# A change to a kernel

A Trainium2 kernel in Tile. Each change is traced through the code before it is run; then its result is given, and at the end why.

## The inputs

From the reference program:

~~~python
D_MODEL = 1024
BATCH = 1
SEQ = 256
DEPTH = 2
GRID_W = 64
CTX_LEN = 256
RWKV_HEADS = 8
RWKV_HEAD_DIM = 64
RWKV_WIDTH = RWKV_HEADS * RWKV_HEAD_DIM
DECAY_LORA = 64
AAA_LORA = 64
GN_EPS = 64e-5
NA_HEADS = 8
NA_HEAD_DIM = 64
NA_WIDTH = NA_HEADS * NA_HEAD_DIM
NA_WIN_R = 8
NA_WIN_C = 16
DIFF_HEADS = 4
DIFF_QK_DIM = 64
DIFF_V_DIM = 2 * DIFF_QK_DIM
DIFF_WIDTH = DIFF_HEADS * DIFF_V_DIM
Q_BLOCK = 128
ROPE_THETA = 10000.0
SUBLN_EPS = 1e-5
N_BRANCH = 3
BRANCH_WIDTH = 512
RMS_EPS = 1e-6
NEG_INF = -1e30
RWKV_SHIFT_WIDTH = 3 * RWKV_WIDTH + 2 * DECAY_LORA + 2 * AAA_LORA
DIFF_QKV_WIDTH = 2 * (DIFF_HEADS * 2 * DIFF_QK_DIM) + DIFF_WIDTH
IN_SIZES = (RWKV_SHIFT_WIDTH, RWKV_WIDTH,
            3 * NA_WIDTH, NA_WIDTH,
            DIFF_QKV_WIDTH, DIFF_WIDTH,
            N_BRANCH * D_MODEL)
D_IN = sum(IN_SIZES)
kernel_name = "hybrid_rwkv7_natten_diffattn_parallel_block"
_drawn_inputs = setup_inputs
def setup_inputs(seed: int = 0) -> dict:
    key = jax.random.key(seed)
    ks = jax.random.split(key, 26)
    f32 = jnp.float32
    D, L = D_MODEL, DEPTH
    nrm = lambda k, shape, s: jax.random.normal(k, shape, f32) * s
    return {
        "x": nrm(ks[0], (BATCH, SEQ, D), 1.0),
        "c": nrm(ks[1], (BATCH, D), 1.0),
        "ctx": nrm(ks[2], (BATCH, CTX_LEN, D), 1.0),
        "c_ctx": nrm(ks[3], (D,), 1.0),
        "w_mod": nrm(ks[4], (L, D, 3 * D), 0.5 * D ** -0.5),
        "b_mod": nrm(ks[5], (L, 3 * D), 0.02),
        "g_pre": 1.0 + nrm(ks[6], (L, D), 0.05),
        "g_post": 1.0 + nrm(ks[7], (L, D), 0.05),
        "w_in": nrm(ks[8], (L, D, D_IN), D ** -0.5),
        "shift_mu": jax.random.uniform(ks[9], (L, 2, RWKV_SHIFT_WIDTH), f32, 0.0, 0.5),
        "k_k": 0.85 + nrm(ks[10], (L, RWKV_WIDTH), 0.05),
        "k_a": 1.0 + nrm(ks[11], (L, RWKV_WIDTH), 0.05),
        "r_k": nrm(ks[12], (L, RWKV_HEADS, RWKV_HEAD_DIM), 0.1),
        "w0": jax.random.uniform(ks[13], (L, 2, RWKV_WIDTH), f32, -6.0, -1.0),
        "w_up": nrm(ks[14], (L, 2, DECAY_LORA, RWKV_WIDTH), 0.1),
        "a0": nrm(ks[15], (L, 2, RWKV_WIDTH), 0.1),
        "a_up": nrm(ks[16], (L, 2, AAA_LORA, RWKV_WIDTH), 0.5 * AAA_LORA ** -0.5),
        "ln_x_g": 1.0 + nrm(ks[17], (L, RWKV_WIDTH), 0.05),
        "ln_x_b": nrm(ks[18], (L, RWKV_WIDTH), 0.02),
        "rpb": nrm(ks[19], (L, NA_HEADS, 2 * NA_WIN_R - 1, 2 * NA_WIN_C - 1), 0.1),
        "lam_q": nrm(ks[20], (L, 2, DIFF_QK_DIM), 0.1),
        "lam_k": nrm(ks[21], (L, 2, DIFF_QK_DIM), 0.1),
        "diff_subln": 1.0 + nrm(ks[22], (L, DIFF_V_DIM), 0.05),
        "w_branch": nrm(ks[23], (L, N_BRANCH, BRANCH_WIDTH, D), BRANCH_WIDTH ** -0.5),
        "w_out": nrm(ks[24], (L, D, D), D ** -0.5),
    }
def setup_inputs(seed=0):
    import zlib
    import numpy as np
    out = dict(_drawn_inputs(seed))
    spreads = {}
    factors = {'g_post': 2.711,
     'a0': 4.408,
     'ln_x_g': 3.565,
     'ln_x_b': 8.0,
     'rpb': 41.576,
     'lam_k': 4.978,
     'diff_subln': 5.38}
    for name, (base, spread) in spreads.items():
        noise = np.random.default_rng([zlib.crc32(name.encode()), seed]).standard_normal(out[name].shape)
        drawn = base * np.exp(spread * noise) if base else spread * noise
        out[name] = __import__('jax').numpy.asarray(drawn.astype(out[name].dtype))
    for name, factor in factors.items():
        out[name] = (out[name] * factor).astype(out[name].dtype)
    return out
~~~

## The kernel

This version passes the check below. Parts that the changes do not touch are left out, as marked.

~~~python
import math
from contextlib import ExitStack
import numpy as np
import concourse.bass as bass
import concourse.tile as tile
from concourse import mybir
from concourse._compat import with_exitstack
F32 = mybir.dt.float32
F32R = mybir.dt.float32r
I32 = mybir.dt.int32
AF = mybir.ActivationFunctionType
ALU = mybir.AluOpType
AX = mybir.AxisListType
PSUM = bass.MemoryType.PSUM
DRAM = bass.MemoryType.DRAM
L = 2
NX = 256
T = 512
# ... lines 19 to 44 left out
    same = p[:, None] // 64 == p[None] // 64
# ... lines 46 to 67 left out
def _layout(x, c, ctx, c_ctx, w_mod, b_mod, g_pre, g_post, w_in, shift_mu, k_k, k_a, r_k,
# ... lines 69 to 97 left out
    cs = np.clip(ci - 8, 0, 48)
    ok = (ci[None] >= cs[:, None]) & (ci[None] < cs[:, None] + 16)
# ... lines 100 to 102 left out
    g = A(rpb)[:, :, dr[:, None, :, None], dc[None, :, None, :]]
    g = np.where(ok[None, None, None, :, None, :], g, np.float32(NEG))
    out["nb"] = g.reshape(L, 4, 2, 2, 128, 256).transpose(0, 3, 1, 4, 2, 5)
    out["cst"] = _constants()
    return {k: np.ascontiguousarray(v, dtype=np.float32) for k, v in out.items()}
NSLOT = 49
class K:
    def __init__(self, tc, io, out, dbg=None):
# ... lines 111 to 116 stand in the diff
    def small(self, w, dt=F32):
        self.n += 1
        return self.smp.tile([128, w], dt, tag=f"s{w}", name=f"s{self.n}")
    def ps(self, tag, shape=(128, 512)):
        self.n += 1
# ... lines 122 to 127 stand in the diff
        return self.nc.vector.tensor_reduce(out=out, in_=in_, axis=AX.X, op=op, **kw)
    def vtr(self, out, in_):
        return self.nc.vector.transpose(out=out, in_=in_)
    def tt(self, out, a, b, op, eng=None):
        return (eng or self.nc.vector).tensor_tensor(out=out, in0=a, in1=b, op=op)
    def ts(self, out, a, s1, s2=None, op0=ALU.mult, op1=None, eng=None):
        kw = dict(op1=op1) if op1 is not None else {}
        return (eng or self.nc.vector).tensor_scalar(out=out, in0=a, scalar1=s1, scalar2=s2, op0=op0, **kw)
    def stt(self, out, a, s, b, op0, op1):
        return self.nc.vector.scalar_tensor_tensor(out=out, in0=a, scalar=s, in1=b, op0=op0, op1=op1)
    def mm(self, out, lhsT, rhs, start=True, stop=True):
        return self.nc.tensor.matmul(out, lhsT=lhsT, rhs=rhs, start=start, stop=stop)
    def tr(self, out, in_):
        k = in_.shape[0]
        return self.nc.tensor.transpose(out, in_, self.ident[0:k, 0:k])
    def copyp(self, out, in_):
        return self.nc.gpsimd.tensor_scalar(out=out, in0=in_, scalar1=1.0, scalar2=None, op0=ALU.mult)
    def rsqrt(self, v, n, scale, eps, op=ALU.add, rows=128):
        a, y, t = self.small(n), self.small(n), self.small(n)
        self.ts(a, v, scale, eps, ALU.mult, op)
        self.ts(y.bitcast(I32), a.bitcast(I32), -0.5, float(0x5F3759DF), ALU.mult, ALU.add)
        self.ts(a, a, -0.5)
        for _ in range(3):
            self.tt(t, y, y, ALU.mult)
            self.tt(t, t, a, ALU.mult)
            self.stt(y, t, 1.5, y, ALU.add, ALU.mult)
        return y
# ... lines 155 to 161 stand in the diff
        h = self.wh.tile([128, 1024], F32R, tag="wh", name=f"wh{self.n}")
        lo = self.wh.tile([128, 1024], F32R, tag="wl", name=f"wl{self.n}")
        self.act(h, w)
        self.tt(lo, w, h.bitcast(F32), ALU.subtract)
        return (h.rearrange("p (a b) -> p a b", a=4), lo.rearrange("p (a b) -> p a b", a=4))
    def split_act(self, src, dhi, dlo, scale=None):
        if scale is None:
            self.act(dhi, src)
            self.tt(dlo, src, dhi.bitcast(F32), ALU.subtract)
        else:
            self.act(dhi, src, scale=scale)
            self.stt(dlo, src, scale, dhi.bitcast(F32), ALU.mult, ALU.subtract)
    def mm3(self, out, lh, rh, start, stop):
        self.mm(out, lh[0], rh[0], start, False)
        self.mm(out, lh[0], rh[1], False, False)
        self.mm(out, lh[1], rh[0], False, stop)
    def z_pair(self, l, c, c0, n):
        wi = self.io["wi"]
        p = [self.ps("z", (128, n)) for _ in range(2)]
        for kh in range(2):
            w = self.split(wi[l, c, kh])
            for j in range(2):
                for k in range(4):
# ... lines 185 to 190 stand in the diff
        p = [self.ps("z", (128, 2, 256)) for _ in range(2)]
        for kh in range(2):
            w = self.split(wi[l, c, kh])
            for t in range(4):
                for k in range(4):
# ... lines 196 to 201 stand in the diff
            else:
                self.cp(dst[t][:, off:off + 256], p[t // 2][:, t % 2, :])
    def params(self, l):
# ... lines 205 to 216 stand in the diff
        self.tt(d[:, 0:14], P["mup"], P["mun"], ALU.add)
        self.ts(d[:, 0:14], d[:, 0:14], -1.0, 1.0, ALU.mult, ALU.add)
        P["kkh"] = d[:, 14:18]
        self.ts(P["kkh"], P["kk"], 0.5)
        P["ka2"] = d[:, 18:22]
        self.ts(P["ka2"], P["ka"], 0.5)
        P["ka1"] = d[:, 22:26]
        self.ts(P["ka1"], P["ka"], -0.5, 1.0, ALU.mult, ALU.add)
        P["a0h"] = d[:, 26:34]
        self.ts(P["a0h"], P["a0"], 0.5)
        li = 0.8 - 0.6 * math.exp(-0.3 * l)
        P["sub"] = d[:, 34:35]
        self.ts(P["sub"], P["subln"], 1.0 - li)
        lam = P["lam"]
        pr = self.slot((128, 2, 64))
        self.tt(pr, lam[:, 0:128].rearrange("p (a b) -> p a b", a=2),
                lam[:, 128:256].rearrange("p (a b) -> p a b", a=2), ALU.mult)
        e = d[:, 36:38]
        self.red(e, pr, ALU.add)
        self.act(e, e, AF.Exp)
        P["nlam"] = d[:, 38:39]
        self.tt(P["nlam"], d[:, 37:38], d[:, 36:37], ALU.subtract)
        self.ts(P["nlam"], P["nlam"], -li, None, ALU.add)
        return P
    def cvec(self):
# ... lines 242 to 269 stand in the diff
        for s in range(2):
# ... lines 271 to 279 stand in the diff
        for half in range(2):
            p = self.ps("b", (128, 2, 256))
            for j in range(2):
                r = 32 * (2 * half + j) + s
                self.mm(p[:, j, :], self.ident[:, r:r + 1].to_broadcast([128, 128]), P["gt"])
            self.act(G[half], p.rearrange("p a b -> p (a b)"))
        return G
    def pre(self, P, xs):
        hi = [self.slot(dt=F32R) for _ in range(8)]
        lo = [self.slot(dt=F32R) for _ in range(8)]
        ss = self.small(8)
# ... lines 291 to 305 left out
        for k in range(8):
# ... lines 307 to 310 left out
            for s in range(2):
                c = slice(256 * s, 256 * s + 256)
                self.ts(h[:, c], p[:, c], P["A"][:, s, k:k + 1], P["B"][:, s, k:k + 1], ALU.mult, ALU.add)
            self.split_act(h, hi[k], lo[k])
        self.h = (hi, lo)
    def shift(self, P, ps, j, n):
        o = self.slot((128, n))
        self.act(o, ps, AF.Copy, scale=P["mu1"][:, j:j + 1])
        o3, p3 = (a.rearrange("p (s t) -> p s t", t=256) for a in (o, ps))
# ... lines 320 to 346 stand in the diff
            for hf in range(2):
                p = self.ps("b", (128, 2, 256))
                for t in range(2):
                    tt = 2 * hf + t
                    self.mm(p[:, t, :], tw[d][:, 128 * tt:128 * tt + 128], P["wup"][:, d, 256 * g:256 * g + 256])
                o = self.slot((128, 2, 256))
                self.act(o, p, AF.Tanh, scale=0.5)
                self.ts(o, o, 1.0, None, ALU.add)
                r.append(o)
            lw.append(r)
        ssp = self.ps("b", (128, 2, 4, 2))
        for j in range(2):
            i = 2 * g + j
            sq = self.slot()
            self.act(sq, kS[j], AF.Square, scale=P["kk"][:, i:i + 1])
# ... lines 362 to 365 left out
        kkh = []
        for j in range(2):
            i = 2 * g + j
            o = self.slot()
            self.act(o, kS[j], AF.Copy, scale=P["kkh"][:, i:i + 1])
            p = self.ps("b")
            for t in range(4):
                b = self.slot((128, 2, 64))
                self.cp(b, rn[:, j, t].to_broadcast([128, 2, 64]))
# ... lines 375 to 385 stand in the diff
        nc = self.nc
        AR, BK, bv = [], [], []
        base = 256 if sg == 0 else 0
        sl = slice(base, base + 256)
        self.n += 1
        PC = self.par.tile([128, 4, 4], F32, tag="PC", bufs=2, name=f"PC{self.n}")
        for j in range(2):
            i = 2 * g + j
            La = self.ps("b", (128, 2, 256))
            for d in range(2):
                tri = self.trif if d == 0 else self.trib
                for t in range(2):
                    self.mm(La[:, d, 128 * t:128 * t + 128],
                            lw[d][1 - sg][:, t, 128 * j:128 * j + 128], tri)
            Pi = self.pi.tile([128, 2, 4, 65], F32, tag="pi", name=f"pi{self.n}_{j}")
# ... lines 401 to 407 stand in the diff
            for d in range(2):
                for q in range(2):
                    e = Pi[64 * q:64 * q + 64, d, :, 64 * (1 - d)]
                    self.cp(PC[64 * d:64 * d + 64, :, 2 * j + q], e if d == 0 else e[:, ::-1])
            th = self.slot((128, 2, 256))
            for d in range(2):
                p = self.ps("b", (128, 256))
                self.mm(p, P["aup"][64 * d:64 * d + 64, 128 * i:128 * i + 128],
# ... lines 416 to 435 left out
            AR.append(ar)
            BK.append(bk)
            if wy:
                k0 = kd[:, 0, :]
                self.tt(k0, k0, kd[:, 1, :], ALU.add)
                self.stt(k0, rS[j][:, sl], P["rk"][:, i:i + 1], k0, ALU.mult, ALU.mult)
                p = self.ps("b", (128, 256))
                self.mm(p, self.ones, k0)
# ... lines 444 to 449 stand in the diff
        nc = self.nc
        base = 256 if sg == 0 else 0
        W = 128 if wy else 64
        UV = [self.slot((128, 2, 4, 64)) for _ in range(4)]
        p = self.ps("b", (128, 2, 256))
        for t in range(2):
            for j in range(2):
                self.tr(p[:, t, 128 * j:128 * j + 128], vS[j][:, base + 128 * t:base + 128 * t + 128])
# ... lines 458 to 467 left out
        for cp in range(2):
            for d in range(2):
                p = [self.ps("a", (128, 2, 2, W)) for _ in range(2)]
                for cc in range(2):
                    for j in range(2):
                        for q in range(2):
                            r = slice(64 * q, 64 * q + 64)
                            self.mm(p[q][:, cc, j, :], BK[d, j][r, 2 * cp + cc, :], AR[d, j][r, 2 * cp + cc, 0:W])
                m = self.maskf if d == 0 else self.maskb
                m = m[:, 0:W].rearrange("p (o w) -> p o w", o=1).to_broadcast([128, 4, W])
                for q in range(2):
# ... lines 479 to 484 stand in the diff
        for cp in range(2):
            for d in range(2):
# ... lines 487 to 493 left out
        X = self.inv.tile([128, 32, 32], F32, tag="X", bufs=2, name=f"X{self.n}")
        Tm = self.inv.tile([128, 32, 32], F32, tag="Tm", name=f"Tm{self.n}")
        self.vtr(X[0:64], Z[0:64])
# ... lines 497 to 509 stand in the diff
        self.vtr(RB, Tm.rearrange("p a b -> p b a"))
        T64 = self.T64[self.tflip]
# ... lines 512 to 523 left out
        for d in range(2):
            rs, ra = (slice(0, 32), slice(32, 64)) if d == 0 else (slice(96, 128), slice(64, 96))
            cs = slice(32, 64) if d == 0 else slice(0, 32)
# ... lines 527 to 533 left out
        EE = self.ps("a", (128, 16, 32))
        for d in range(2):
            rs, ra = (slice(0, 32), slice(32, 64)) if d == 0 else (slice(96, 128), slice(64, 96))
            R = RA if d == 0 else RB
            for k in range(16):
# ... lines 539 to 544 stand in the diff
                for cp in range(2):
                    for j in range(2):
                        src = AR[d, j][64 * hp:64 * hp + 64, 2 * cp:2 * cp + 2, 0:64]
# ... lines 548 to 557 left out
        Y = self.slot((128, 2, 4, 64)) if wy else None
# ... lines 559 to 562 left out
        for n in range(4):
# ... lines 564 to 601 left out
                Hn = self.st.tile([128, 4, 64], F32, tag="H", bufs=2, name=f"H{self.n}_{n}")
# ... lines 603 to 612 left out
            if wy:
# ... lines 614 to 618 left out
                for d in range(2):
                    c = cd[d]
                    r = slice(64 * (c % 2), 64 * (c % 2) + 64)
                    if n < 2:
                        if d:
                            self.act(Y[r, c // 2], yp[r])
                        else:
                            self.cp(Y[r, c // 2], yp[r])
# ... lines 627 to 632 stand in the diff
        Y3 = Y.rearrange("p t h i -> p (t h) i")
        mu = self.small(8)
        self.red(mu, Y3, ALU.add)
        self.ts(mu, mu, -1.0 / 64)
        yc = self.slot((128, 8, 64))
        self.tt(yc, Y3, mu.rearrange("p (a o) -> p a o", o=1).to_broadcast([128, 8, 64]), ALU.add)
        sq = self.slot((128, 8, 64))
        self.act(sq, yc, AF.Square)
# ... lines 641 to 645 left out
        base = 256 if sg == 0 else 0
        for j in range(2):
            i = 2 * g + j
            p = self.ps("b", (128, 256))
            for t in range(2):
                self.tr(p[:, 128 * t:128 * t + 128], y4[:, t, 128 * j:128 * j + 128])
            o = self.slot((128, 256))
            gt = self.gate_load(l, 0, i, base, 256)
# ... lines 654 to 691 stand in the diff
        if scale != 1.0:
            self.ts(m, m, scale)
# ... lines 694 to 712 stand in the diff
                    self.act(o, p[j])
# ... lines 714 to 729 stand in the diff
                PT[hp] = [self.slot((128, 2, 256)) for _ in range(2)]
                for qt in range(2):
                    s = self.ps("a")
                    self.mm(s, q[i][r, 128 * qt:128 * qt + 128], k[i][r, :])
                    self.tt(s[:, 0:256], s[:, 0:256], nb[qt][:, hp, :], ALU.add)
                    p, rd = self.softmax(s, 512)
                    self.ts(p, p, rd)
                    pt = self.ps("b", (128, 4, 128))
                    for t in range(4):
# ... lines 739 to 744 stand in the diff
                    PT[hp].append(self.slot((128, 2, 256)))
                    for qt in range(2):
                        s = self.ps("a", (128, 256))
                        self.mm(s, q[i][r, 256 + 128 * qt:384 + 128 * qt], k[i][r, 256:512])
                        p, rd = self.softmax(s, 256)
                        self.ts(p, p, rd)
                        pt = self.ps("b", (128, 2, 128))
# ... lines 752 to 757 stand in the diff
                    self.mm(o[64 * hp:64 * hp + 64, 0:256], v[t][:, 128 * i + 64 * hp:128 * i + 64 * hp + 64],
                            PT[hp][t // 2][:, t % 2], t == 0, t == 3)
            if not last:
                for t in range(2):
                    for hp in range(2):
                        self.mm(o[64 * hp:64 * hp + 64, 256:512],
                                v[2 + t][:, 128 * i + 64 * hp:128 * i + 64 * hp + 64],
                                PT[hp][2][:, t], t == 0, t == 1)
            gt = self.gate_load(l, 1, i, 0, nq)
            of = self.slot((128, nq))
# ... lines 768 to 782 stand in the diff
                    rp = self.ps("b", (128, 256))
                    self.mm(rp, self.rot, o[:, 0:256])
                    t = self.slot((128, 256))
                    self.tt(t, rp, self.sin, ALU.mult)
# ... lines 787 to 796 stand in the diff
            nk, k0 = (4, 0) if qt < 2 else (2, 256)
            op = self.ps("cy"[qt % 2], (128, 4, 128))
            for h in range(4):
                pm = []
                for m in range(2):
                    r = slice(64 * m, 64 * m + 64)
                    s = self.ps("a", (128, 128 * nk))
                    self.mm(s, q[h][r, 128 * qt:128 * qt + 128], k[h][r, k0:512])
# ... lines 805 to 807 left out
                (p0, r0), (p1, _) = pm
                self.ts(p0, p0, r0)
                self.stt(p0, p1, c, p0, ALU.mult, ALU.add)
                pt = self.ps("b", (128, nk, 128))
                for t in range(nk):
                    self.tr(pt[:, t], p0[:, 128 * t:128 * t + 128])
                wt = self.slot((128, nk, 128))
                self.act(wt, pt)
# ... lines 816 to 821 stand in the diff
        ss = self.small(4 * nqt)
# ... lines 823 to 829 stand in the diff
        og = []
        for h in range(4):
            p = self.ps("b", (128, nq))
            for qt in range(nqt):
                self.tr(p[:, 128 * qt:128 * qt + 128], O[qt][:, h])
            gt = self.gate_load(l, 2, h, 0, nq)
            of = self.slot((128, nq))
# ... lines 837 to 850 stand in the diff
                if acc[dt] is None:
                    acc[dt] = self.slot((128, nq))
                    self.stt(acc[dt], th, 1.0, p, ALU.add, ALU.mult)
# ... lines 854 to 859 stand in the diff
            hl = (self.slot((128, nq), F32R), self.slot((128, nq), F32R))
            self.split_act(acc[k], *hl, scale=0.25)
            s.append(hl)
        nt = nq // 128
        y = [[self.slot(), self.slot()] for _ in range(nt)]
        for c in range(4):
            ws = [self.split(self.io["wo"][l, c, kh]) for kh in range(2)]
            p = [self.ps("z", (128, 2, 256)) for _ in range(nt // 2)]
# ... lines 868 to 880 left out
    def residual(self, l, P, y, xsrc, last):
        nt = len(y)
        ss = self.small(2 * nt)
        for t in range(nt):
            for j in range(2):
                junk = self.slot()
                self.act(junk, y[t][j], AF.Square, accum_out=ss[:, 2 * t + j:2 * t + j + 1])
        s4 = self.small(nt)
        self.red(s4, ss.rearrange("p (t j) -> p t j", j=2), ALU.add)
        rs = self.rsqrt(s4, nt, 1.0 / 1024, RMS_EPS)
        xs = []
        for s in range(nt // 2):
            G = self.gate_rows(P, s)
            for t in (2 * s, 2 * s + 1):
# ... lines 895 to 908 stand in the diff
        tc, nc, io = self.tc, self.nc, self.io
        with ExitStack() as es:
            pool = lambda name, bufs, **kw: es.enter_context(tc.tile_pool(name=name, bufs=bufs, **kw))
            self.const = pool("const", 1)
            self.par = pool("par", 1)
            self.slab = pool("slab", NSLOT)
# ... lines 915 to 920 left out
            self.gs, self.gl = pool("gs", 2), pool("gl", 2)
# ... lines 922 to 924 left out
            self.gd = [[dr.tile([128, T], F32, tag=f"gd{l}_{i}", name=f"gd{l}_{i}") for i in range(12)] for l in range(L)]
            self.md = [[dr.tile([128, T], F32, tag=f"md{l}_{i}", name=f"md{l}_{i}") for i in range(24)] for l in range(L)]
# ... lines 927 to 970 stand in the diff
    arrays = _layout(**inputs)
    nc = _bacc.Bacc("TRN2", target_bir_lowering=False, num_devices=1)
    io = {k: nc.dram_tensor(f"in_{k}", v.shape, F32, kind="ExternalInput").ap() for k, v in arrays.items()}
    out = nc.dram_tensor("out_x", (NX, 1024), F32, kind="ExternalOutput").ap()
    with tile.TileContext(nc) as tc:
        K(tc, io, out).run()
    r = _run(nc, [{f"in_{k}": v for k, v in arrays.items()}], core_ids=[0])
    return r.results[0]["out_x"].reshape(1, NX, 1024)
~~~

## The check

Each version is built for the chip and then run in the instruction-level simulator with its race detector on. The run must end, and the outputs must be finite and agree with the reference within bounds. A version can fail by a data race, a semaphore race, a deadlock, NaN or inf, wrong values, a read of memory that it has not written, or a refusal by the build. The simulator fills memory that was never written with NaN and refuses most reads of bytes that still belong to an earlier tile. Tile gives a tile its slot at its first write; tiles of one tag take their slots in the order in which the code first writes them, while other ready work may be reordered; a deadlock over slots is found when the kernel is built.

## Change 1, to the kernel above

~~~diff
--- before.py
+++ after.py
@@ -111,6 +111,9 @@
         self.tc, self.nc, self.io, self.out = tc, tc.nc, io, out
         self.dbg = dbg or {}
         self.n = 0
+        self.have = {}
+        self.yl = (8, 4, 20, 5, 5, 2.5, 2, 4, 3)
+        self.prio = None
     def slot(self, shape=(128, 512), dt=F32):
         self.n += 1
         return self.slab.tile(list(shape), dt, tag="k", name=f"k{self.n}")
@@ -122,6 +125,12 @@
         return self.psp.tile(list(shape), F32, tag=tag, bufs=self.psb.get(tag, 2), name=f"{tag}{self.n}")
     def act(self, out, in_, func=AF.Copy, **kw):
         return self.nc.scalar.activation(out=out, in_=in_, func=func, **kw)
+    def dma(self, eng, out, in_):
+        return eng.dma_start(out=out, in_=in_)
+    def mset(self, eng, ap, v):
+        return eng.memset(ap, v)
+    def rcp(self, out, in_):
+        return self.nc.vector.reciprocal(out=out, in_=in_)
     def cp(self, out, in_):
         return self.nc.vector.tensor_copy(out, in_)
     def red(self, out, in_, op, **kw):
@@ -155,7 +164,7 @@
     def chunk(self, ap):
         self.n += 1
         w = self.wr.tile([128, 1024], F32, tag="wr", name=f"wr{self.n}")
-        self.nc.sync.dma_start(out=w, in_=ap.rearrange("p a b -> p (a b)"))
+        self.dma(self.nc.sync, w, ap.rearrange("p a b -> p (a b)"))
         return w
     def split(self, ap):
         w = self.chunk(ap)
@@ -185,6 +194,8 @@
                     kk = 4 * kh + k
                     self.mm3(p[j], [a[:, k, 128 * j:128 * j + 128] for a in w],
                              [h[kk][:, c0:c0 + n] for h in self.h], kk == 0, kk == 7)
+            if kh == 0:
+                yield n * 0.0102
         return p
     def z_tok(self, l, c, dst, off):
         wi = self.io["wi"]
@@ -196,6 +207,8 @@
                     kk = 4 * kh + k
                     self.mm3(p[t // 2][:, t % 2, :], [h[kk][:, 128 * t:128 * t + 128] for h in self.h],
                              [a[:, k, :] for a in w], kk == 0 and t % 2 == 0, kk == 7 and t % 2 == 1)
+            if kh == 0:
+                yield 5.2
         for t in range(4):
             if t % 2:
                 self.act(dst[t][:, off:off + 256], p[t // 2][:, t % 2, :])
@@ -205,12 +218,12 @@
         nc, io = self.nc, self.io
         P = {}
         pc = self.par.tile([128, NPC], F32, tag="pc", bufs=2, name=f"pc{l}")
-        nc.gpsimd.dma_start(out=pc, in_=io["pc"][l])
+        self.dma(nc.gpsimd, pc, io["pc"][l])
         for k, (a, b) in PCOL.items():
             P[k] = pc[:, a:b]
         for nm, shp in (("wup", [65, 2, 512]), ("aup", [128, 512]), ("lam", [128, 256])):
             t = self.par.tile(shp, F32, tag=nm, name=f"{nm}{l}")
-            nc.gpsimd.dma_start(out=t, in_=io[nm][l])
+            self.dma(nc.gpsimd, t, io[nm][l])
             P[nm] = t
         d = self.par.tile([128, 64], F32, tag="dv", bufs=2, name=f"dv{l}")
         P["mu1"] = d[:, 0:14]
@@ -242,28 +255,28 @@
         c = self.const.tile([128, 8, 2], F32, tag="cv", name="cv")
         th = self.const.tile([128, 8, 2], F32, tag="cvt", name="cvt")
         self.cs = self.const.tile([128, 8, 16, 2], F32, tag="cs", name="cs")
-        self.nc.gpsimd.dma_start(out=c, in_=self.io["cv"])
+        self.dma(self.nc.gpsimd, c, self.io["cv"])
         self.act(th, c, AF.Tanh, scale=0.5)
         self.stt(th, th, 1.0, c, ALU.add, ALU.mult)
         self.ts(self.cs, th.rearrange("p k (o s) -> p k o s", o=1).to_broadcast([128, 8, 16, 2]), 0.5)
-    def mod(self, l, P):
-        io = self.io
-        rows = [self.slot(), self.slot()]
-        for i in range(2):
-            self.nc.gpsimd.dma_start(out=rows[i], in_=io["rows"][l, :, 512 * i:512 * i + 512])
-        mp1, mp2 = self.ps("b", (128, 2, 256)), self.ps("b", (128, 256))
-        for part in range(3):
-            for k in range(8):
-                w = self.chunk(io["wm"][l, part, k])
-                for g in range(4):
-                    o = mp1[32 * g:32 * g + 32, part, :] if part < 2 else mp2[32 * g:32 * g + 32, :]
-                    self.mm(o, self.cs[:, k].rearrange("p a b -> p (a b)"), w[:, 256 * g:256 * g + 256],
-                            k == 0, k == 7)
-        r1 = self.slot()
-        self.tt(r1, mp1.rearrange("p a b -> p (a b)"), rows[0], ALU.add)
+    def mod_part(self, l, part, out):
+        for k in range(8):
+            w = self.chunk(self.io["wm"][l, part, k])
+            for g in range(4):
+                self.mm(out[32 * g:32 * g + 32, :], self.cs[:, k].rearrange("p a b -> p (a b)"),
+                        w[:, 256 * g:256 * g + 256], k == 0, k == 7)
+            if k % 4 == 3:
+                yield 2.0
+    def mod_rows(self, l, P):
+        row = self.slot()
+        self.dma(self.nc.gpsimd, row, self.io["rows"][l, :, 0:512])
+        mp = self.ps("b", (128, 2, 256))
+        for part in range(2):
+            yield from self.mod_part(l, part, mp[:, part, :])
+        self.tt(row, mp.rearrange("p a b -> p (a b)"), row, ALU.add)
         tq = self.ps("b", (128, 4, 4, 32))
         for q in range(4):
-            self.tr(tq[:, q].rearrange("p a b -> p (a b)"), r1[:, 128 * q:128 * q + 128])
+            self.tr(tq[:, q].rearrange("p a b -> p (a b)"), row[:, 128 * q:128 * q + 128])
         A = self.par.tile([128, 2, 4, 2], F32, tag="mA", bufs=2, name=f"mA{l}")
         B = self.par.tile([128, 2, 4, 2], F32, tag="mB", bufs=2, name=f"mB{l}")
         gp = P["gpre"].rearrange("p (g q) -> p g q", q=2)
@@ -271,9 +284,14 @@
             self.stt(A[:, s], tq[:, 2:4, :, s].rearrange("p q g -> p g q"), 1.0, gp, ALU.add, ALU.mult)
             self.cp(B[:, s], tq[:, 0:2, :, s].rearrange("p q g -> p g q"))
         P["A"], P["B"] = A.rearrange("p s g q -> p s (g q)"), B.rearrange("p s g q -> p s (g q)")
+    def mod_gate(self, l, P):
+        row = self.slot()
+        self.dma(self.nc.gpsimd, row, self.io["rows"][l, :, 512:1024])
+        mp = self.ps("b", (128, 256))
+        yield from self.mod_part(l, 2, mp)
         gt = self.par.tile([128, 256], F32, tag="gt", bufs=2, name=f"gt{l}")
-        self.tt(gt, mp2, rows[1][:, 0:256], ALU.add)
-        self.tt(gt, gt, rows[1][:, 256:512], ALU.mult)
+        self.tt(gt, mp, row[:, 0:256], ALU.add)
+        self.tt(gt, gt, row[:, 256:512], ALU.mult)
         P["gt"] = gt
     def gate_rows(self, P, s):
         G = [self.slot(), self.slot()]
@@ -320,27 +338,31 @@
         self.stt(o3[:, :, 1:], p3[:, :, :-1], P["mup"][:, j:j + 1], o3[:, :, 1:], ALU.mult, ALU.add)
         self.stt(o3[:, :, :-1], p3[:, :, 1:], P["mun"][:, j:j + 1], o3[:, :, :-1], ALU.mult, ALU.add)
         return o
+    def rwkv_z(self, l, P, g, nq):
+        r = []
+        for c, n in ((2 + g, T), (g, nq), (4 + g, T)):
+            p = yield from self.z_pair(l, c, 0, n)
+            r.append([self.shift(P, p[j], 2 * c + j, n) for j in range(2)])
+            yield n * 0.0102
+        self.have["rz", l, g] = r
     def rwkv(self, l, P, last):
         nq = NX if last else T
-        pw, pa = self.z_pair(l, 6, 0, T)
+        pw, pa = yield from self.z_pair(l, 6, 0, T)
         wl = self.shift(P, pw, 12, T)
         la = self.shift(P, pa, 13, T)
         tw = []
         for d in range(2):
             t = self.slot((65, 512))
             self.act(t[0:64], wl[64 * d:64 * d + 64], AF.Tanh)
-            self.nc.gpsimd.memset(t[64:65], 1.0)
+            self.mset(self.nc.gpsimd, t[64:65], 1.0)
             tw.append(t)
+        for _ in self.rwkv_z(l, P, 0, nq):
+            pass
         for g in range(2):
-            self.rwkv_group(l, P, g, nq, last, tw, la)
+            yield from self.rwkv_group(l, P, g, nq, last, tw, la)
     def rwkv_group(self, l, P, g, nq, last, tw, la):
         nc = self.nc
-        pk = self.z_pair(l, 2 + g, 0, T)
-        kS = [self.shift(P, pk[j], 4 + 2 * g + j, T) for j in range(2)]
-        pr = self.z_pair(l, g, 0, nq)
-        rS = [self.shift(P, pr[j], 2 * g + j, nq) for j in range(2)]
-        pv = self.z_pair(l, 4 + g, 0, T)
-        vS = [self.shift(P, pv[j], 8 + 2 * g + j, T) for j in range(2)]
+        kS, rS, vS = self.need("rz", l, g)
         lw = []
         for d in range(2):
             r = []
@@ -375,11 +397,12 @@
                 self.tr(p[:, 128 * t:128 * t + 128], b.rearrange("p a b -> p (a b)"))
             self.tt(o, o, p, ALU.mult)
             kkh.append(o)
+        yield 10
         H = None
         for sg in range(2):
             wy = sg == 1 or not last
-            AR, BK, PC, bv = self.rwkv_prep(P, g, sg, wy, kS, rS, vS, kkh, lw, la)
-            H, Y = self.rwkv_seg(l, g, sg, wy, AR, BK, vS, PC, H)
+            AR, BK, PC, bv = yield from self.rwkv_prep(P, g, sg, wy, kS, rS, vS, kkh, lw, la)
+            H, Y = yield from self.rwkv_seg(l, g, sg, wy, AR, BK, vS, PC, H)
             if wy:
                 self.readout(l, P, g, sg, Y, bv)
     def rwkv_prep(self, P, g, sg, wy, kS, rS, vS, kkh, lw, la):
@@ -401,7 +424,7 @@
             Pv = self.slot((128, 2, 256))
             inc = bass.AP(Pi.tensor, Pi.offset + 1, [list(Pi.ap[0]), [259, 2], [65, 4], [1, 64]])
             for d in range(2):
-                nc.gpsimd.memset(Pi[:, d, :, 64 * d:64 * d + 1], 1.0)
+                self.mset(nc.gpsimd, Pi[:, d, :, 64 * d:64 * d + 1], 1.0)
             La4 = La.rearrange("p d (c t) -> p d c t", t=64)
             self.act(inc, La4, AF.Exp)
             self.act(Pv, La, AF.Exp, scale=-1.0)
@@ -444,6 +467,7 @@
                 o = self.slot((128, 256))
                 self.tt(o, vS[j][:, sl], p, ALU.mult)
                 bv.append(o)
+            yield self.yl[0]
         return ({(d, j): AR[j][:, d] for d in range(2) for j in range(2)},
                 {(d, j): BK[j][:, d] for d in range(2) for j in range(2)}, PC, bv)
     def rwkv_seg(self, l, g, sg, wy, AR, BK, vS, PC, H):
@@ -479,6 +503,7 @@
                     s = self.slot((128, 2, 2, W))
                     self.tt(s.rearrange("p c j w -> p (c j) w"), p[q].rearrange("p c j w -> p (c j) w"), m, ALU.mult)
                     S[d, q, cp] = s
+            yield self.yl[1]
         sc = lambda d, h, c: S[d, h % 2, c // 2][:, c % 2, h // 2, :]
         pack = lambda h, c: 8 * (h % 2) + 2 * c + h // 2
         Z = self.Zb
@@ -497,13 +522,14 @@
         self.vtr(X[64:128].rearrange("p a b -> p b a"), Z[64:128])
         nc.gpsimd.affine_select(out=Tm, in_=X, pattern=[[1, 32], [-1, 32]], compare_op=ALU.is_gt,
                                 fill=0.0, base=0, channel_multiplier=0)
-        nc.gpsimd.memset(Tm.rearrange("p a b -> p (a b)")[:, 0:1024:33], 1.0)
+        self.mset(nc.gpsimd, Tm.rearrange("p a b -> p (a b)")[:, 0:1024:33], 1.0)
         for s in range(1, 31):
             m = 31 - s
             tmp = self.inv.tile([128, m, s], F32, tag="tmp", bufs=2, name=f"tmp{self.n}_{s}")
             self.tt(tmp, X[:, s + 1:, s:s + 1].to_broadcast([128, m, s]),
                     Tm[:, s:s + 1, 0:s].to_broadcast([128, m, s]), ALU.mult)
             self.tt(Tm[:, s + 1:, 0:s], Tm[:, s + 1:, 0:s], tmp, ALU.add)
+        yield self.yl[2]
         RA = self.inv.tile([128, 32, 32], F32, tag="X", bufs=2, name=f"RA{self.n}")
         RB = self.inv.tile([128, 32, 32], F32, tag="X", bufs=2, name=f"RB{self.n}")
         self.vtr(RA, Tm)
@@ -539,6 +565,7 @@
                 self.mm(EE[rs, k, :], Qs[ra, k, :], R[ra, :, k])
         self.act(T64[0:32, :, 32:64], EE[0:32])
         self.cp(T64[96:128, :, 0:32], EE[96:128])
+        yield self.yl[3]
         for d in range(2):
             r = slice(64 * d, 64 * d + 64)
             for hp in range(2):
@@ -627,6 +654,7 @@
                     else:
                         self.tt(Y[r, c // 2], yp[r], Y[r, c // 2], ALU.add)
             H = Hn
+            yield self.yl[4]
         return H, Y
     def readout(self, l, P, g, sg, Y, bv):
         nc = self.nc
@@ -654,38 +682,42 @@
             self.act(o, p, AF.Identity, scale=P["lng"][:, i:i + 1], bias=P["lnb"][:, i:i + 1])
             self.tt(o, o, bv[j], ALU.add)
             self.tt(o, o, gt, ALU.mult)
-            nc.gpsimd.dma_start(out=self.od[l][i][:, base:base + 256], in_=o)
+            self.dma(nc.gpsimd, self.od[l][i][:, base:base + 256], o)
     def rwkv_out(self, l, nq):
         og = []
         for i in range(4):
             o = self.slot((128, nq))
-            self.nc.gpsimd.dma_start(out=o, in_=self.od[l][i][:, :nq])
+            self.dma(self.nc.gpsimd, o, self.od[l][i][:, :nq])
             og.append((self.slot((128, nq), F32R), self.slot((128, nq), F32R)))
             self.split_act(o, *og[-1])
         return og
     def gate_load(self, l, b, i, c0, n):
+        self.need("gate", l, 4 * b + i)
         t = self.gl.tile([128, n], F32, tag="gl", name=f"gl{self.n}_{b}{i}{c0}")
         self.n += 1
-        self.nc.gpsimd.dma_start(out=t, in_=self.gd[l][4 * b + i][:, c0:c0 + n])
+        self.dma(self.nc.gpsimd, t, self.gd[l][4 * b + i][:, c0:c0 + n])
         return t
-    def gates(self, l, n, which):
-        c0s = (7, 15, 23)
-        for b in which:
-            if b < 3:
-                for jj in range(2):
-                    p = self.z_pair(l, c0s[b] + jj, 0, n)
-                    for j in range(2):
-                        th = self.gs.tile([128, n], F32, tag="gs", name=f"gs{self.n}_{j}")
-                        self.act(th, p[j], AF.Tanh, scale=0.5)
-                        self.stt(th, th, 1.0, p[j], ALU.add, ALU.mult)
-                        self.nc.gpsimd.dma_start(out=self.gd[l][4 * b + 2 * jj + j][:, :n], in_=th)
-            else:
-                for jj in range(4):
-                    p = self.z_pair(l, 25 + 4 * (b - 3) + jj, 0, n)
-                    for j in range(2):
-                        th = self.gs.tile([128, n], F32, tag="gs", name=f"gs{self.n}_{j}")
-                        self.act(th, p[j], AF.Tanh, scale=0.5)
-                        self.nc.gpsimd.dma_start(out=self.md[l][8 * (b - 3) + 2 * jj + j][:, :n], in_=th)
+    def gates(self, l, n, b):
+        for jj in range(2):
+            p = yield from self.z_pair(l, (7, 15, 23)[b] + jj, 0, n)
+            for j in range(2):
+                th = self.gs.tile([128, n], F32, tag="gs", name=f"gs{self.n}_{j}")
+                self.act(th, p[j], AF.Tanh, scale=0.5)
+                self.stt(th, th, 1.0, p[j], ALU.add, ALU.mult)
+                i = 4 * b + 2 * jj + j
+                self.dma(self.nc.gpsimd, self.gd[l][i][:, :n], th)
+                self.have["gate", l, i] = True
+            yield n * 0.0102
+    def mgates(self, l, n, b):
+        for jj in range(4):
+            p = yield from self.z_pair(l, 25 + 4 * b + jj, 0, n)
+            for j in range(2):
+                th = self.gs.tile([128, n], F32, tag="gs", name=f"gs{self.n}_{j}")
+                self.act(th, p[j], AF.Tanh, scale=0.5)
+                i = 8 * b + 2 * jj + j
+                self.dma(self.nc.gpsimd, self.md[l][i][:, :n], th)
+                self.have["mgate", l, i] = True
+            yield n * 0.0102
     def softmax(self, s, nk, scale=1.0):
         m = self.small(1)
         self.red(m, s, ALU.max, negate=True)
@@ -694,19 +726,18 @@
         p, den = self.slot((128, nk)), self.small(1)
         self.act(p, s, AF.Exp, scale=scale, bias=m, accum_out=den)
         rd = self.small(1)
-        self.nc.vector.reciprocal(out=rd, in_=den)
+        self.rcp(rd, den)
         return p, rd
-    def na(self, l, last):
-        nc = self.nc
-        nq = NX if last else T
+    def na_z(self, l, nq):
         q, k = [], []
         for jj in range(2):
-            p = self.z_pair(l, 9 + jj, 0, nq)
+            p = yield from self.z_pair(l, 9 + jj, 0, nq)
             for j in range(2):
                 o = self.slot((128, nq))
                 self.act(o, p[j], scale=0.125)
                 q.append(o)
-            p = self.z_pair(l, 11 + jj, 0, T)
+            yield nq * 0.0102
+            p = yield from self.z_pair(l, 11 + jj, 0, T)
             for j in range(2):
                 o = self.slot()
                 if j:
@@ -714,16 +745,23 @@
                 else:
                     self.cp(o, p[j])
                 k.append(o)
+            yield 5.2
         v = [self.slot() for _ in range(4)]
         for jj in range(2):
-            self.z_tok(l, 13 + jj, v, 256 * jj)
+            yield from self.z_tok(l, 13 + jj, v, 256 * jj)
+            yield 5.2
+        self.have["na", l] = q, k, v
+    def na(self, l, last):
+        nc = self.nc
+        nq = NX if last else T
+        q, k, v = self.need("na", l)
         og = []
         for i in range(4):
             PT = {}
             nb = []
             for qt in range(2):
                 b = self.slot((128, 2, 256))
-                nc.gpsimd.dma_start(out=b, in_=self.io["nb"][l, qt, i])
+                self.dma(nc.gpsimd, b, self.io["nb"][l, qt, i])
                 nb.append(b)
             for hp in range(2):
                 r = slice(64 * hp, 64 * hp + 64)
@@ -739,6 +777,7 @@
                         self.tr(pt[:, t], p[:, 128 * t:128 * t + 128])
                     for hf in range(2):
                         self.act(PT[hp][hf][:, :, 128 * qt:128 * qt + 128], pt[:, 2 * hf:2 * hf + 2])
+                    yield self.yl[5]
             if not last:
                 for hp in range(2):
                     r = slice(64 * hp, 64 * hp + 64)
@@ -752,6 +791,7 @@
                         for t in range(2):
                             self.tr(pt[:, t], p[:, 128 * t:128 * t + 128])
                         self.act(PT[hp][2][:, :, 128 * qt:128 * qt + 128], pt)
+                        yield self.yl[6]
             o = self.ps("cy"[i % 2], (128, nq))
             for t in range(4):
                 for hp in range(2):
@@ -768,15 +808,13 @@
             self.tt(of, o, gt, ALU.mult)
             og.append((self.slot((128, nq), F32R), self.slot((128, nq), F32R)))
             self.split_act(of, *og[-1])
-        return og
-    def diff(self, l, P, last):
-        nc = self.nc
-        nq = NX if last else T
+        self.have["og", l, 1] = og
+    def diff_z(self, l, nq):
         qk = [[], []]
         for w in range(2):
             n = nq if w == 0 else T
             for jj in range(2):
-                p = self.z_pair(l, 17 + 2 * w + jj, 0, n)
+                p = yield from self.z_pair(l, 17 + 2 * w + jj, 0, n)
                 for j in range(2):
                     o = self.slot((128, n))
                     self.act(o, p[j])
@@ -787,10 +825,17 @@
                     self.tt(o[:, 0:256], o[:, 0:256], self.cos, ALU.mult)
                     self.tt(o[:, 0:256], o[:, 0:256], t, ALU.add)
                     qk[w].append(o)
+                yield n * 0.0102
         q, k = qk
         v = [self.slot() for _ in range(4)]
         for jj in range(2):
-            self.z_tok(l, 21 + jj, v, 256 * jj)
+            yield from self.z_tok(l, 21 + jj, v, 256 * jj)
+            yield 5.2
+        self.have["diff", l] = q, k, v
+    def diff(self, l, P, last):
+        nc = self.nc
+        nq = NX if last else T
+        q, k, v = self.need("diff", l)
         nqt = 2 if last else 4
         O = []
         for qt in range(nqt):
@@ -816,6 +861,7 @@
                 for t in range(nk):
                     self.mm(op[:, h, :], wt[:, t], v[t + k0 // 128][:, 128 * h:128 * h + 128],
                             t == 0, t == nk - 1)
+                yield self.yl[7] if qt < 2 else self.yl[8]
             o = self.slot((128, 4, 128))
             self.act(o, op)
             O.append(o)
@@ -823,7 +869,7 @@
         for qt in range(nqt):
             sq = self.slot((128, 4, 128))
             self.act(sq, O[qt], AF.Square)
-            nc.vector.tensor_reduce(out=ss[:, 4 * qt:4 * qt + 4], in_=sq, axis=AX.X, op=ALU.add)
+            self.red(ss[:, 4 * qt:4 * qt + 4], sq, ALU.add)
         rs = self.rsqrt(ss, 4 * nqt, 1.0 / 128, SUBLN_EPS).rearrange("p (a b o) -> p a b o", b=4, o=1)
         for qt in range(nqt):
             self.tt(O[qt], O[qt], rs[:, qt].to_broadcast([128, 4, 128]), ALU.mult)
@@ -837,14 +883,16 @@
             self.stt(of, p, P["sub"], gt, ALU.mult, ALU.mult)
             og.append((self.slot((128, nq), F32R), self.slot((128, nq), F32R)))
             self.split_act(of, *og[-1])
-        return og
-    def merge(self, l, b, og, acc, nq):
+        self.have["og", l, 2] = og
+    def merge(self, l, b, acc, nq):
+        og = self.rwkv_out(l, nq) if b == 0 else self.need("og", l, b)
         for c in range(4):
             w = self.split(self.io["wb"][l, b, c])
             for j in range(2):
                 dt = 2 * c + j
+                self.need("mgate", l, 8 * b + dt)
                 th = self.gl.tile([128, nq], F32, tag="gl", name=f"ml{self.n}_{dt}")
-                self.nc.gpsimd.dma_start(out=th, in_=self.md[l][8 * b + dt][:, :nq])
+                self.dma(self.nc.gpsimd, th, self.md[l][8 * b + dt][:, :nq])
                 p = self.ps("z", (128, nq))
                 for k in range(4):
                     self.mm3(p, [a[:, k, 128 * j:128 * j + 128] for a in w], og[k], k == 0, k == 3)
@@ -854,6 +902,7 @@
                 else:
                     self.stt(th, th, 1.0, p, ALU.add, ALU.mult)
                     self.tt(acc[dt], acc[dt], th, ALU.add, self.nc.gpsimd)
+            yield nq * 0.0102
     def outproj(self, l, acc, nq):
         s = []
         for k in range(8):
@@ -895,14 +944,14 @@
                 r = []
                 for j in range(2):
                     xo = self.slot()
-                    self.nc.sync.dma_start(out=xo, in_=xsrc[128 * t:128 * t + 128, 512 * j:512 * j + 512])
+                    self.dma(self.nc.sync, xo, xsrc[128 * t:128 * t + 128, 512 * j:512 * j + 512])
                     self.stt(y[t][j], y[t][j], rs[:, t:t + 1], G[j], ALU.mult, ALU.mult)
                     self.tt(xo, xo, y[t][j], ALU.add)
                     r.append(xo)
                     if last:
-                        self.nc.sync.dma_start(out=self.out[128 * t:128 * t + 128, 512 * j:512 * j + 512], in_=xo)
+                        self.dma(self.nc.sync, self.out[128 * t:128 * t + 128, 512 * j:512 * j + 512], xo)
                     elif t < 2:
-                        self.nc.gpsimd.dma_start(out=self.xd[128 * t:128 * t + 128, 512 * j:512 * j + 512], in_=xo)
+                        self.dma(self.nc.gpsimd, self.xd[128 * t:128 * t + 128, 512 * j:512 * j + 512], xo)
                 xs.append(r)
         return xs
     def run(self):
@@ -927,44 +976,82 @@
             self.od = [[dr.tile([128, T], F32, tag=f"od{l}_{i}", name=f"od{l}_{i}") for i in range(4)] for l in range(L)]
             self.xd = dr.tile([NX, 1024], F32, tag="xd", name="xd")
             cst = self.const.tile([128, NCC], F32, tag="cst", name="cst")
-            nc.gpsimd.dma_start(out=cst, in_=io["cst"])
+            self.dma(nc.gpsimd, cst, io["cst"])
             for k, (a, b) in CCOL.items():
                 setattr(self, k, cst[:, a:b])
             self.Zb = self.const.tile([128, 32, 32], F32, tag="Zb", name="Zb")
-            nc.gpsimd.memset(self.Zb, 0.0)
+            self.mset(nc.gpsimd, self.Zb, 0.0)
             self.T64 = [self.const.tile([128, 16, 64], F32, tag=f"T64{i}", name=f"T64{i}") for i in range(2)]
             for t in self.T64:
-                nc.gpsimd.memset(t, 0.0)
+                self.mset(nc.gpsimd, t, 0.0)
             self.tflip = 0
             xs = []
             for t in range(4):
                 r = []
                 for j in range(2):
                     o = self.slot()
-                    nc.scalar.dma_start(out=o, in_=io["xt"][128 * t:128 * t + 128, 512 * j:512 * j + 512])
+                    self.dma(nc.scalar, o, io["xt"][128 * t:128 * t + 128, 512 * j:512 * j + 512])
                     r.append(o)
                 xs.append(r)
             self.cvec()
             P = self.params(0)
-            self.mod(0, P)
+            for _ in self.mod_rows(0, P):
+                pass
             for l in range(L):
                 last = l == L - 1
                 nq = NX if last else T
                 self.pre(P, xs)
-                self.gates(l, nq, [0])
-                self.rwkv(l, P, last)
-                self.gates(l, nq, range(1, 6))
                 acc = [None] * 8
-                og = self.na(l, last)
-                self.merge(l, 0, self.rwkv_out(l, nq), acc, nq)
-                self.merge(l, 1, og, acc, nq)
-                og = self.diff(l, P, last)
-                self.merge(l, 2, og, acc, nq)
+                def fill1():
+                    if l == 0:
+                        yield from self.mod_gate(l, P)
+                    yield from self.gates(l, nq, 0)
+                    yield from self.gates(l, nq, 1)
+                    yield from self.rwkv_z(l, P, 1, nq)
+                    yield from self.gates(l, nq, 2)
+                    for b in range(3):
+                        yield from self.mgates(l, nq, b)
+                    yield from self.na_z(l, nq)
+                self.weave(self.rwkv(l, P, last), fill1())
+                self.weave(self.na(l, last), self.chain(self.merge(l, 0, acc, nq), self.diff_z(l, nq)))
+                nxt = []
+                if not last:
+                    PN = self.params(l + 1)
+                    nxt = [self.mod_rows(l + 1, PN), self.mod_gate(l + 1, PN)]
+                self.weave(self.diff(l, P, last), self.chain(self.merge(l, 1, acc, nq), *nxt))
+                for _ in self.merge(l, 2, acc, nq):
+                    pass
                 y = self.outproj(l, acc, nq)
                 xs = self.residual(l, P, y, io["xt"] if l == 0 else self.xd, last)
                 if not last:
-                    P = self.params(l + 1)
-                    self.mod(l + 1, P)
+                    P = PN
+    def chain(self, *gens):
+        for g in gens:
+            yield from g
+    def need(self, *key):
+        while key not in self.have:
+            next(self.fill)
+        return self.have[key]
+    def weave(self, main, fill):
+        self.fill = fill
+        debt = 0.0
+        while True:
+            try:
+                if self.prio:
+                    with self.tc.high_priority(self.prio):
+                        w = next(main)
+                else:
+                    w = next(main)
+            except StopIteration:
+                break
+            debt += w
+            while debt > 0:
+                try:
+                    debt -= next(fill)
+                except StopIteration:
+                    break
+        for _ in fill:
+            pass
 def kernel(**inputs):
     import concourse.bacc as _bacc
     from concourse.bass_utils import run_bass_kernel_spmd as _run
~~~

### Trace

1. Hunks in order.
 - `__init__`: adds `have`, `yl`, `prio`. Helpers `dma`, `mset`, `rcp` wrap the same calls.
 - `chunk`: same DMA into tag `wr`.
 - `z_pair`, `z_tok`: each becomes a generator with a `yield` after `kh == 0`. Two PSUM tiles of tag `z` are then half accumulated.
 - `params`, `cvec`: wrapper calls only.
 - `mod`: split into `mod_part`, `mod_rows`, `mod_gate`. One `row` slot each, one accumulating tile of tag `b`.
 - `rwkv_z`: new. Three `z_pair` calls and six `k` slots, stored under `have["rz", l, g]`.
 - `rwkv`, `rwkv_group`, `rwkv_prep`, `rwkv_seg`: yields added.
 - `gates`, `mgates`: one branch per call, `have` keys set after each store to `gd`/`md`.
 - `na_z`, `diff_z`: projections moved out, 12 `k` slots each.
 - `merge`: fetches `og` and calls `need`.
 - `run`, `chain`, `need`, `weave`: interleave main and fill generators.

2. New calls, operand legality. `rcp` stays on the vector engine. `mset` goes to gpsimd on SBUF tiles only. `self.tt(row, mp..., row, ALU.add)` has one PSUM input and writes SBUF; the Trainium skill's PSUM page allows one PSUM tensor input to VectorE. In-place with identical patterns. In `mod_gate`, `gt` reads `mp` and `row[:, 0:256]`, then `row[:, 256:512]`, and the DMA filled all 512 columns from `rows[l, :, 512:1024]`. Closed.

3. Is `P["gt"]` defined before use? `gate_rows` runs from `residual`, after the weave has drained `fill1`, which starts with `mod_gate` when `l == 0`. For layer 1, `nxt` holds `mod_gate(l + 1, PN)`, drained by `for _ in fill`, and `P = PN` follows. Closed.

4. Who writes `gd`/`md` before they are read? `gate_load` calls `need("gate", l, 4*b+i)`, which advances the fill until the store has been emitted. For b=0, i=0..3 this covers `gates(l, nq, 0)`. `merge` inside a fill calls `need("mgate", ...)`; if that key were missing, `next(self.fill)` would re-enter a running generator. The first weave drains all three `mgates`, so the keys exist. `need("og", l, 1)` in the third stage follows the drained `na`. Closed.

5. How many PSUM buffers can tag `z` have? The `psb` table is left out, so the printed uses must bound it. PSUM has 8 banks, and a `[128, 512]` fp32 tile fills one.
 - Tag `a`: `rwkv_seg` writes `p[0]` and `p[1]` alternately before reading either, so likely 2.
 - Tag `b`: the passing `mod` writes `mp1` and `mp2` before reading either, so likely 2.
 - Tags `c` and `y`: `"cy"[i % 2]` names both, so at least 1 each.
 - Tag `z`: `z_pair` writes 2 before reading either, so likely 2. The total is 2+2+1+1+2 = 8, so `z` likely has 2.

6. First trips of the first weave, l=0, in code order. `weave` calls `next(main)`. `rwkv` enters `z_pair(l, 6, 0, T)`: tiles M0, M1 of tag `z` receive their kh=0 matmuls, then `yield n * 0.0102` = 5.2224.
 - Fill, first `next`: `mod_gate`, k=0..3, yields 2.0; debt 3.2224.
 - Second `next`: k=4..7, yields 2.0; debt 1.2224, still above 0.
 - Third `next`: `gt` is finished; `gates(l, nq, 0)` enters `z_pair(l, 7, 0, 512)`. Tiles F0, F1 of tag `z` get their kh=0 matmuls, yield 5.2224; debt -4.0.
 The fill is now suspended between kh=0 and kh=1, with F0 and F1 open.

7. Does F0/F1 waiting for M0/M1 already block? Main resumes with kh=1 of M. Its `wh`/`wl` tiles follow only F's kh=0 ones; its `wr` tile also follows `mod_gate`'s. The M matmuls target tiles that have slots. `shift` then reads M0, M1 and frees them, after which F0, F1 take both `z` slots. This needs two `wh` buffers (F's kh=0 tile is held meanwhile), and merely that. No cycle here.

8. What follows in main? `for _ in self.rwkv_z(l, P, 0, nq): pass` discards its yields, so the fill is not advanced. It emits three whole `z_pair` calls: tiles K0..K5 of tag `z`, and six splits, each with one `wr`, one `wh`, one `wl`. K0 and K1 need the slots of F0 and F1. Those are released only after F's kh=1 matmuls and the `act`/`stt` in `gates` that read them, which come later in the code, at the next return to the fill.

9. Can F's kh=1 be scheduled ahead of K, being independent of it? Its matmuls need the `h` and `l` tiles of its own `split`, which is the seventh of tags `wr`, `wh`, `wl` after the suspension. Tiles of one tag are first written in code order.
 - Split 1 (K, kh=0): `wh`, `wl` written. Their readers are matmuls into K0/K1, which have no slot. Held.
 - Split 2 (K, kh=1): likewise held.
 - Splits 3 to 6 belong to the r and v pairs, whose `z` tiles come after K0/K1 in tag order. All held.
 - Split 7 (F, kh=1) needs a seventh `wh` while six are held.
 With B buffers of `wh` and B below 7, the write of split B+1 waits on the matmuls of split 1. Those wait on F0/F1, which wait on split 7, which stands behind split B+1. That is a closed cycle.

10. Could B be 7? The pool lines are left out, so a lower bound in bytes per partition:
 - slab 49*2048 = 100352; `wh`+`wl` 7*8192 = 57344; `wr` at least 4096: 161792.
 - `Zb` 4096, `T64` 8192, `X` 8192, `Tm` 4096, `tmp` 2*960 = 1920: 188288.
 - `wup` 4096, `aup` 2048, `lam` 1024, `gt` 2048: 197504.
 - `gs` 4096, `gl` 4096, `cs` 1024, `H` 2048, `pi` 2080: 210848.
 - constants `ident`, `ones`, `rot` 512 each, `cos`, `sin` 1024 each: 214432.
 The Trainium skill's SBUF page gives about 208 KiB usable, 212992. The masks, `pc`, `dv` and the AR storage are not yet counted. Seven buffers do not fit, so the cycle stands.

11. Would layer 1 do the same? There nq=256: debt 5.2224, then 2.6112 at F's half and 2.6112 after its first pair, giving 0. The fill stops outside a `z_pair`. Only layer 0 is caught, because `mod_gate` shifts the phase.

12. Slab pressure in the na weave. At the seventh yield of head 0, `merge` c=3 runs with h 16, q/k/v 12, PT 6, og of branch 0 8, acc[0..6] 7 = 49. acc[7] is written after the last read of that og. This just fits. The rwkv stage depends on left-out lines and is not needed for the finding.

13. Weighing. Data order, keys and operands close. The half-open fill pair against a fully drained `rwkv_z` over two `z` banks forms a cycle independent of timing, met at the very start of layer 0. The forecast is that the build reports a deadlock over slots, before any value is computed.

Verdict before the run: it deadlocks (chance of passing: 8 in 100).

### Result

The version deadlocked.

~~~text
DeadlockException: Deadlock detected!
Tile pi161_1_1096 (needed by I-1098, InstMemset from kernel.py::131) is waiting for a slot of tag 'pi' of pool 'pi' (bufs=1); all of that tag's slots are held by pi152_0_1019.
Tile wup1_6901 (needed by I-6902, InstDMACopy from kernel.py::129) is waiting for a slot of tag 'wup' of pool 'par' (bufs=1); all of that tag's slots are held by wup0_210.
Tile aup1_6903 (needed by I-6904, InstDMACopy from kernel.py::129) is waiting for a slot of tag 'aup' of pool 'par' (bufs=1); all of that tag's slots are held by aup0_212.
Tile z103_649 (needed by I-657, InstMatmult from kernel.py::148) is waiting for a slot of tag 'z' of pool 'psp' (bufs=2); all of that tag's slots are held by z95_573, z96_574.
Tile b125_871 (needed by I-872, InstMatmult from kernel.py::148) is waiting for a slot of tag 'b' of pool 'psp' (bufs=2); all of that tag's slots are held by b121_859, b123_865.
Tile wh111_723 (needed by I-725, InstActivation from kernel.py::127) is waiting for a slot of tag 'wh' of pool 'wh' (bufs=2); all of that tag's slots are held by wh105_653, wh106_683.
Tile wr118_821 (needed by I-822, InstDMACopy from kernel.py::129) is waiting for a slot of tag 'wr' of pool 'wr' (bufs=3); all of that tag's slots are held by wr111_721, wr112_751, wr117_791.
If the tiles on a line above must be live at the same time, raise bufs= for their tag or give some of them another tag.
  line 1062, in kernel: with tile.TileContext(nc) as tc:
~~~

## Trying a fix

Steps 8 and 9 found it: z103 (K0) waits on half-open z95 and z96 (F0, F1), while wh105 and wh106 fill both wh buffers. With bufs=2, layer 1's full fill pair also blocks; the slab counts likewise speak against early `rwkv_z`, `na_z`, `diff_z`.

~~~diff
--- before.py
+++ after.py
@@ -348,5 +348,5 @@
     def rwkv(self, l, P, last):
         nq = NX if last else T
-        pw, pa = yield from self.z_pair(l, 6, 0, T)
+        pw, pa = self.finish(self.z_pair(l, 6, 0, T))
         wl = self.shift(P, pw, 12, T)
         la = self.shift(P, pa, 13, T)
@@ -1008,11 +1008,13 @@
                     yield from self.gates(l, nq, 0)
                     yield from self.gates(l, nq, 1)
+                    yield from self.gates(l, nq, 2)
+                    for b in range(2):
+                        yield from self.mgates(l, nq, b)
                     yield from self.rwkv_z(l, P, 1, nq)
-                    yield from self.gates(l, nq, 2)
-                    for b in range(3):
-                        yield from self.mgates(l, nq, b)
-                    yield from self.na_z(l, nq)
+                    yield from self.mgates(l, nq, 2)
                 self.weave(self.rwkv(l, P, last), fill1())
-                self.weave(self.na(l, last), self.chain(self.merge(l, 0, acc, nq), self.diff_z(l, nq)))
+                self.finish(self.na_z(l, nq))
+                self.weave(self.na(l, last), self.merge(l, 0, acc, nq))
+                self.finish(self.diff_z(l, nq))
                 nxt = []
                 if not last:
@@ -1026,4 +1028,10 @@
                 if not last:
                     P = PN
+    def finish(self, gen):
+        while True:
+            try:
+                next(gen)
+            except StopIteration as e:
+                return e.value
     def chain(self, *gens):
         for g in gens:
~~~

Main now finishes all its direct z work before the fill starts, and later main work reaches z only through `need`, so no half-open pair faces another. Moving the slab-heavy projections leaves `diff_z` near 44 live slots, but the merge beside `na` still reaches 49 of 49. Left-out slots in `rwkv_seg`, or another use of z there, remain the risk, yet the odds are better than even. Chance of passing: 77 in 100.

The patched version passed the check.

The pass is of all the hunks together. By the code, finishing main's first `z_pair` before the fill starts is what removes the reported cycle, but no run tested any hunk alone. Moving `rwkv_z(l, P, 1, nq)` later and taking `na_z` and `diff_z` out of the weaves rests on slab counts over left-out lines. These moves are more than the reported cycle needs, and taking `na_z` and `diff_z` out gives up their interleaving in code order. The patched version was not run on a chip. Draining the fill's open pair before `rwkv_z` would be another place to mend layer 0.

## Why change 1 failed

The deciding rule, from the check's text, is that tiles of one tag are first written in code order, so a suspended pair's later splits cannot pass the held ones ahead of them. Before the change, `z_pair` had no `yield`: both values of `kh` and the reads that free the pair were emitted before any other pair opened. The waits on tags `b`, `pi`, `wup` and `aup` are likely followers.

On a chip. The build stops while the instructions are being ordered, so no program exists and nothing reaches a chip.

The trace in hindsight. The trace's forecast of a deadlock was right, and by the real cause: steps 6, 8 and 9 decided it. Step 9 has a miscount: "the seventh of tags `wr`, `wh`, `wl` after the suspension". Main's own kh=1 split comes first, then the six of `rwkv_z`, so the fill's is the eighth. Six splits still stand held ahead of it, as the step lists. The message settles step 5's inferred two `z` buffers and step 10's doubt about seven `wh` buffers; step 10 rested partly on left-out constant shapes.

Step 11's "Only layer 0 is caught" is false, although its arithmetic is right and the build never got that far. In layer 1 the fill emits both splits of its first pair while main's pair is half accumulated. Those two splits hold both `wh` buffers for matmuls into `z` tiles without a slot. Main's own kh=1 split stands behind them, so main never frees its `z` slots. `self.finish` around `z_pair(l, 6, 0, T)` removes this cycle too.

Step 12's total of 49 adds up, but it looks at one point of the na weave only, and the patched version takes `diff_z` out of that weave. Its pass therefore does not show whether the original order would have fitted the slab. The message named no second fault.

To carry over. When projections become generators, check at each yield which PSUM tiles stay half accumulated, and whether the other side then drains code needing the same tag without advancing the suspended one. Compare the splits emitted in between with the staging buffers, because one tag's first writes follow code order.
